# A change to a kernel

A Trainium2 kernel in Tile. Each change is traced through the code before it is run; then its result is given, and at the end why.

## The inputs

From the reference program:

~~~python
D_MODEL = 1024
BATCH = 1
SEQ = 512
DEPTH = 2
CHUNK = 64
N_EVEN = (DEPTH + 1) // 2
N_ODD = DEPTH // 2
D_FF = 2816
DEEPNORM_ALPHA = (2 * DEPTH) ** 0.25
DEEPNORM_BETA = (8 * DEPTH) ** -0.25
LN_EPS = 1e-5
NEG_INF = -1e30
ATT_HEAD_DIM = 64
ATT_WIDTH = 3 * D_MODEL // 4
ATT_HEADS = ATT_WIDTH // ATT_HEAD_DIM
N_PREV_CHUNKS = 8
N_BAND = N_PREV_CHUNKS + 1
REL_CLIP = 128
SSM_WIDTH = D_MODEL - ATT_WIDTH
SSM_GROUP = 16
SSM_GROUPS = SSM_WIDTH // SSM_GROUP
SSM_STATE = 64
DT_MIN = 1e-3
DT_MAX = 1e-1
POOL_WINDOWS = (2, 4, 8, 16)
POOL_WIDTH = D_MODEL // 2
POOL_GROUP = POOL_WIDTH // len(POOL_WINDOWS)
SGU_WIDTH = D_MODEL - POOL_WIDTH
SGU_CHUNK = 128
SGU_HEADS = 4
SGU_HEAD_DIM = SGU_WIDTH // SGU_HEADS
AB_IN = 3 * ATT_WIDTH + SSM_WIDTH
CD_IN = POOL_WIDTH + 2 * SGU_WIDTH
kernel_name = 'hybrid_chunk_causal_encoder'
_first_inputs = setup_inputs
_narrow_inputs = setup_inputs
~~~

The reference program's inputs, by name, type and shape:

~~~text
x: float32 [1, 512, 1024]
ln_g: float32 [2, 3, 1024]
ln_b: float32 [2, 3, 1024]
ffn_w_gate: float32 [2, 2, 1024, 2816]
ffn_w_up: float32 [2, 2, 1024, 2816]
ffn_w_down: float32 [2, 2, 2816, 1024]
ab_w_in: float32 [1, 1024, 2560]
ab_w_out: float32 [1, 1024, 1024]
att_rel_bias: float32 [1, 12, 257]
ssm_a_re: float32 [1, 16, 64]
ssm_a_im: float32 [1, 16, 64]
ssm_log_dt: float32 [1, 16]
ssm_b_re: float32 [1, 16, 64, 16]
ssm_b_im: float32 [1, 16, 64, 16]
ssm_c_re: float32 [1, 16, 16, 64]
ssm_c_im: float32 [1, 16, 16, 64]
ssm_d: float32 [1, 256]
ssm_w_glu: float32 [1, 256, 256]
ssm_b_glu: float32 [1, 256]
cd_w_in: float32 [1, 1024, 1536]
cd_w_out: float32 [1, 1024, 1024]
pool_w: float32 [1, 4, 128, 128]
pool_scale: float32 [1, 512]
sgu_ln_g: float32 [1, 512]
sgu_ln_b: float32 [1, 512]
sgu_w_s: float32 [1, 4, 128, 128]
sgu_b_s: float32 [1, 4, 128]
~~~

## The kernel

This version passes the check below. Parts that the changes do not touch are left out, as marked.

~~~python
import math
from contextlib import contextmanager
from functools import partial
import concourse.bass as bass
import concourse.tile as tile
from concourse import mybir
from concourse.masks import make_identity
from concourse._compat import with_exitstack
F32 = mybir.dt.float32
F32R = mybir.dt.float32r
I32 = mybir.dt.int32
AF = mybir.ActivationFunctionType
ALU = mybir.AluOpType
P = 128
SEQ = 512
D = 1024
NT = SEQ // P
NK = D // P
# ... lines 19 to 23 left out
G = 16
GH = 16
SCH = 8
NC = SEQ // SCH
ALPHA = float(4 ** 0.25)
EPS = 1e-5
RAW = 4
# ... lines 31 to 44 left out
class Trunk:
    def __init__(self, ctx, tc):
# ... lines 47 to 59 left out
        self.ps = ctx.enter_context(tc.tile_pool(name="psum", bufs=8, space=bass.MemoryType.PSUM))
        self.pending, self.mid = [], []
        self.got, self.coming = [], []
        self.dram = ctx.enter_context(tc.tile_pool(name="dram", bufs=1, space=bass.MemoryType.DRAM))
    @contextmanager
    def as_written(self, *engines, after=()):
# ... lines 66 to 68 left out
        start = next(k for k in reversed(range(len(ins))) if ins[k] is last) + 1
# ... lines 70 to 76 left out
    def split(self, src, hi, lo, scale=1.0):
        nc = self.nc
        nc.scalar.activation(out=hi, in_=src, func=AF.Copy, scale=scale)
        if isinstance(scale, float) and scale == 1.0:
            nc.vector.tensor_tensor(out=lo, in0=src, in1=hi.bitcast(F32), op=ALU.subtract)
        else:
            nc.vector.scalar_tensor_tensor(out=lo, in0=src, scalar=scale, in1=hi.bitcast(F32),
                                           op0=ALU.mult, op1=ALU.subtract)
    def load(self, ap, shape):
        if self.got:
            return self.got.pop(0)
        return self.halves(self.fetch(ap, shape), shape)
    def fetch(self, ap, shape):
        raw = self.w.tile([P] + shape, F32, tag="raw", name="raw", bufs=RAW)
        self.nc.sync.dma_start(raw, ap)
        return raw
    def hi_lo(self, shape):
        return [self.w.tile([P] + shape, F32R, tag=n, name=n) for n in ("whi", "wlo")]
    def halves(self, raw, shape):
        hi, lo = self.hi_lo(shape)
        self.split(raw, hi, lo)
        return hi, lo
    def load_next(self):
        if self.coming:
            self.got, got = [], self.got
            got.append(self.load(*self.coming.pop(0)))
            self.got = got
    def mm3(self, ps, ah, al, bh, bl, start, stop, onto=False):
        mm = partial(self.nc.tensor.matmul, skip_group_check=onto)
        mm(ps, ah, bh, start=start, stop=False)
        mm(ps, ah, bl, start=False, stop=False)
        mm(ps, al, bh, start=False, stop=stop)
    def to_xt(self, t, src, hs=(0, 1)):
        for h in hs:
# ... lines 111 to 114 left out
            pv = p.rearrange("p (j c) -> p j c", j=4)
            self.split(pv, self.xh[:, 4 * h:4 * h + 4, t * P:(t + 1) * P],
                       self.xl[:, 4 * h:4 * h + 4, t * P:(t + 1) * P])
    def rstd(self, var, scale, eps):
        nc = self.nc
        v = self.sm.tile([P, 2], F32, name="rs")
# ... lines 121 to 131 stand in the diff
            self.add_to(z[:, h * 512:(h + 1) * 512], p, yscale, s[:, h:h + 1])
        self.ln_rest(t, z, s, (p0, p1), g, b, out, spill, keep)
    def add_to(self, zz, p, scale, total=None):
        self.nc.vector.scalar_tensor_tensor(out=zz, in0=p, scalar=scale, in1=zz, op0=ALU.mult, op1=ALU.add,
                                            **({} if total is None else {"accum_out": total}))
    def ln_rest(self, t, z, s, junk, g, b, out=None, spill=None, keep=False):
        nc = self.nc
        nmu = s[:, 2:3]
        nc.vector.scalar_tensor_tensor(out=nmu, in0=s[:, 0:1], scalar=s[:, 1:2], in1=self.cst[:, 1:2],
                                       op0=ALU.add, op1=ALU.mult)
# ... lines 142 to 148 stand in the diff
        if out is not None:
            for h in range(2):
                c = slice(h * 512, h * 512 + 512)
                nc.vector.scalar_tensor_tensor(out=n[:, c], in0=n[:, c], scalar=rs, in1=b[:, c], op0=ALU.mult, op1=ALU.add)
                nc.sync.dma_start(out[:, c], n[:, c])
            return
        nc.vector.scalar_tensor_tensor(out=n, in0=n, scalar=rs, in1=b, op0=ALU.mult, op1=ALU.add)
        def finish():
            self.to_xt(t, n)
            to = n if spill is not None and not keep else z
            nc.scalar.activation(out=to, in_=n, func=AF.Copy, scale=ALPHA)
            if spill is not None:
                nc.sync.dma_start(spill[t], to)
# ... lines 162 to 165 left out
    def cols(self, bks, stat, a=0, b=SEQ):
        for k in range(NK):
            if k == NK // 2 and self.mid:
                self.mid.pop()()
            for bk, f in bks:
                hi, lo = stat(k, f)
                self.mm3(bk[:, a:b], hi, lo, self.xh[:, k, a:b], self.xl[:, k, a:b], k == 0, k == NK - 1)
    def load_x(self, x, xt):
        w, sync = self.coming, self.nc.sync.dma_start
        def ask(t, h):
            c = slice(512 * h, 512 * h + 512)
            sync(xt[t][:, c], x[t * P:(t + 1) * P, c])
        raw = []
        for h in range(2):
            raw.append(self.fetch(*w[h]))
            ask(0, h)
            ask(1, h)
        bk = self.bank()
        for i in range(WARM):
            self.nc.tensor.transpose(bk[:, 0:P], self.ident, self.ident)
        order = mybir.EngineType.Activation, mybir.EngineType.DVE
        self.got = [self.hi_lo(w[i][1]) for i in range(4)]
        with self.as_written(*order):
            self.split(raw[0], *self.got[0])
            for t in range(2):
                self.to_xt(t, xt[t], (0,))
        ins = self.nc.cur_bb.bb.instructions
        last = [next(i for i in reversed(ins) if i.engine == e) for e in order]
        half = next(i for i in reversed(ins) if i.engine == mybir.EngineType.PE)
        n = len(ins)
        raw.append(self.fetch(*w[2]))
        sync(xt[2], x[2 * P:3 * P])
        raw.append(self.fetch(*w[3]))
        sync(xt[3], x[3 * P:4 * P])
# ... lines 200 to 202 left out
        got = list(self.got)
        def rest():
            with self.as_written(*order, after=last):
                self.split(raw[1], *got[1])
                for t in range(2):
                    self.to_xt(t, xt[t], (1,))
                for i in (2, 3):
                    self.split(raw[i], *got[i])
        self.mid = [rest]
        for t in range(2, NT):
            self.pending.append(lambda t=t: self.to_xt(t, xt[t]))
    def gated(self, fg, wg, wu, keep=1):
        bk, jobs = {}, []
        for m, W in enumerate((wg, wu)):
            Wv = W.rearrange("(k p) f -> p k f", p=P)
            for f in range(2):
                bk[m, f] = self.bank()
            wt = [self.load(Wv[:, kh * 4:kh * 4 + 4, fg * 256:fg * 256 + 256], [4, 256]) for kh in range(2)]
            jobs.append(([(bk[m, f], f) for f in range(2)],
                         lambda k, f, wt=wt: [w[:, k % 4, f * P:f * P + P] for w in wt[k // 4]]))
            if not self.pending:
                self.cols(*jobs.pop())
        if jobs:
            self.cols(*jobs[0], 0, 256)
            self.flush(keep)
            self.mid = [self.flush] if self.pending else []
            self.cols(*jobs[1], 0, 256)
            for m in range(2):
                self.cols(*jobs[m], 256, SEQ)
        return bk
    def plain(self, bk, at, tiles):
        for f in range(2):
# ... lines 235 to 254 stand in the diff
        tq = [pool.tile([P, 2, 4, 256], F32R, tag=f"t{i}", name=f"t{i}") for i in range(4)]
        def whole(out, i, j):
            q = [x[:, 4 * i:4 * i + 4, 256 * j:256 * j + 256].bitcast(F32) for x in (self.xh, self.xl)]
            tt(out=out, in0=q[0], in1=q[1], op=ALU.add)
        def minus(out, a, b):
            tt(out=out, in0=a, in1=b, op=ALU.subtract)
        def keep(i, src):
            self.split(src, tq[i][:, 0], tq[i][:, 1])
# ... lines 263 to 277 left out
    def gated7(self, fg, wg, wu, tq, at, hb, tile):
        tt, act = self.nc.vector.tensor_tensor, self.nc.scalar.activation
        shape = [4, 256]
        X, Y, V, Z = (self.bank() for _ in range(4))
        a11, a12, a21, a22 = (self.fetch(W.rearrange("(k p) f -> p k f", p=P)[:, 4 * kh:4 * kh + 4, fg * 256:fg * 256 + 256],
                                         shape) for W in (wg, wu) for kh in range(2))
        def xq(i, j):
            return [x[:, 4 * i:4 * i + 4, 256 * j:256 * j + 256] for x in (self.xh, self.xl)]
        def part(bk, w, b, start=True):
            for r in range(2):
                for k in range(4):
                    c = slice((1 - r) * P, (2 - r) * P)
                    self.mm3(bk[:, r * 256:r * 256 + 256], w[0][:, k, c], w[1][:, k, c], b[0][:, k], b[1][:, k],
                             start and r == k == 0, k == 3, True)
        w1 = self.halves(a11, shape)
        w2 = self.halves(a12, shape)
        s1 = tile("b11", shape)
        tt(out=s1, in0=a21, in1=a22, op=ALU.add)
        w5 = self.halves(s1, shape)
        part(X, w1, xq(0, 0))
        g = [at.tile([P, SEQ], F32, name="th") for _ in range(2)]
        act(out=g[0], in_=X, func=AF.Copy)
        tt(out=a21, in0=a11, in1=a21, op=ALU.subtract)
        tt(out=a11, in0=s1, in1=a11, op=ALU.subtract)
        w6 = self.halves(a11, shape)
        part(Y, w2, xq(1, 0))
        tt(out=a12, in0=a12, in1=a11, op=ALU.subtract)
        w3 = self.halves(a12, shape)
        part(V, w5, [tq[0][:, i] for i in range(2)])
# ... lines 307 to 313 stand in the diff
        w7 = self.halves(a21, shape)
        part(V, w3, xq(1, 1), False)
        tt(out=g[1], in0=g[1], in1=V, op=ALU.add)
        act(out=g[1], in_=g[1], func=AF.Silu)
        part(Z, w4, [tq[3][:, i] for i in range(2)])
        act(out=flat[:, 0:512], in_=Z, func=AF.Copy)
        part(X, w7, [tq[2][:, i] for i in range(2)], False)
# ... lines 321 to 328 stand in the diff
        tt = nc.vector.tensor_tensor
        wv = wd.rearrange("(j two p) d -> two p j d", two=2, p=P)
        b11, b12, b21, b22 = (wv[i][:, :, c:c + 512] for i in range(2) for c in (0, 512))
        units = [js[i:i + 2] for i in range(0, len(js), 2)]
        Y, Z, X, V = ([self.bank() for _ in range(2)] for _ in range(4))
        def part(b, banks, u, w, start, stop, onto=False):
            hi, lo = w
# ... lines 336 to 342 stand in the diff
                self.add_to(xt[2 * half + t][:, col * 512:col * 512 + 512], banks[t], scale)
        held = []
        for u in units:
            shape, rows = [len(u), 512], slice(u[0], u[-1] + 1)
            at_end = u is units[0], u is units[-1]
            w11, w12 = (tile(n, shape) for n in ("b11", "b12"))
            w21 = self.fetch(b21[:, rows], shape)
            p2 = self.halves(w21, shape)
            nc.sync.dma_start(w11, b11[:, rows])
            p1 = self.halves(w11, shape)
            nc.sync.dma_start(w12, b12[:, rows])
            w22 = self.fetch(b22[:, rows], shape)
            t1 = self.w.tile([P] + shape, F32, tag="raw", name="raw", bufs=RAW)
            tt(out=t1, in0=w11, in1=w12, op=ALU.add)
            tt(out=w12, in0=w12, in1=w22, op=ALU.add)
            tt(out=w11, in0=w11, in1=w12, op=ALU.add)
            tt(out=w21, in0=w21, in1=w11, op=ALU.add)
            q4 = self.halves(w21, shape)
            q5 = self.halves(t1, shape)
# ... lines 362 to 368 stand in the diff
        take(X, 0, 0, 0.5)
        take(V, 1, 1, 0.5)
        for u, shape, rows, w11, w12 in held:
# ... lines 372 to 388 stand in the diff
            for t in range(NT):
                part(F, t, hi, lo)
        kept = [(keep or self.load)(wd[F * P:F * P + P], [D]) for F in Fs[-res:]]
        each = each()
        next(each)
        for t in range(NT):
            for h in range(2):
                for r in range(res):
                    part(Fs[-res + r], t, *kept[r], hs=(h,))
                self.flush(1)
            each.send((t, bk[t]))
    def ffn1(self, wg, wu, wd, g_ap, b_ap, spill, fetch, side, cut=5, n7=3, res=4):
        nc, tc = self.nc, self.tc
        n0 = NF // 2 - n7
# ... lines 403 to 409 stand in the diff
                with tc.tile_pool(name="act0", bufs=1, reuse_waits="tile") as a0:
                    act = {f: tiles(a0, f) for f in range(2 * cut)}
                    act.update(last)
                    steps = iter(())
                    for fg in range(n0):
                        if fg == 1:
                            steps = side([a0.tile([P, 2048], F32R if i == LATE - 1 else F32, name=f"side{i}")
                                          for i in range(LATE)])
                        if fg:
                            for _ in zip(range(S5STEPS[fg - 1]), steps):
                                pass
                        self.plain(self.gated(fg, wg, wu, 0), at, [act[2 * fg], act[2 * fg + 1]])
                    for _ in steps:
                        pass
                    xt = fetch()
                    def add():
                        t, p = yield
                        while True:
                            for h in range(2):
                                self.add_to(xt[t][:, h * 512:h * 512 + 512], p[h], 0.5)
                            t, p = yield
                    self.usual(range(2 * cut), act, wd, res, add)
# ... lines 432 to 446 stand in the diff
                        self.load_next()
                    self.ln_tile(t, xt[t], *p, 0.5, g, b, None, spill, True)
                    t, p = yield
            self.usual(Fs, last, wd, res, norm)
    def ffn7(self, xt, wg, wu, wd, g_ap, b_ap, out=None, fetch=None, groups=(3, 3, 3), res=4, sevens=(3, 5, 6, 8, 9)):
        first = [sum(groups[:i]) for i in range(len(groups) + 1)]
        n7 = first[-1]
# ... lines 454 to 471 stand in the diff
                        bk = self.gated(fg, wg, wu)
                        if fg < n7:
                            self.quarters(bk, at, hb)
                    sl = slot()
                    if fg < n7:
# ... lines 477 to 489 stand in the diff
                        next(sums)
                    if fg == 0 and fetch is not None:
                        xt = fetch()
                    if fg + 1 in first:
                        self.seven(list(range(first[first.index(fg + 1) - 1], fg + 1)), slots, xt, wd, held)
            n = [0]
            def keep(rows, shape):
# ... lines 497 to 503 stand in the diff
                g, b = self.ln_params(g_ap, b_ap, ap, "t0")
                t, p = yield
                while True:
                    if t < NT - 1:
                        self.load_next()
# ... lines 509 to 515 stand in the diff
        ba = []
        def part(bk, t, c, h, hi, lo, i):
            sh, sl = stat[c]
            self.mm3(bk, sh[:, t * P:t * P + P], sl[:, t * P:t * P + P], hi, lo, i == 0, i == 7)
        def fetch(grp, h):
            raw = Wv[:, grp[0]:grp[1] + 1, h * 512:h * 512 + 512]
            return self.load(raw, [2, 512])
        nxt = fetch(groups[0], 0)
        yield
        for gi, grp in enumerate(groups):
            hi, lo = nxt
            if gi == 0:
                ba += [self.bank() for _ in range(NT)]
            for i, c in enumerate(grp):
                for t in range(NT):
                    part(ba[t], t, c, 0, hi[:, i], lo[:, i], gi * 2 + i)
                    if i == 1 and t == 0 and gi < 3:
# ... lines 533 to 539 stand in the diff
                hi, lo = kept[gi]
                for i, c in enumerate(grp):
                    part(bb, t, c, 1, hi[:, i], lo[:, i], gi * 2 + i)
                if gi == 1:
                    self.flush(1)
            if t >= NT - 2:
                self.load_next()
            self.ln_tile(t, get_z(t), ba[t], bb, 1.0, g, b, None, spill)
# ... lines 548 to 554 left out
    def vexp(self, x, xc, kf, p):
# ... lines 556 to 559 left out
        ts(out=kf, in0=kf, scalar1=MAGIC, scalar2=None, op0=ALU.subtract)
        stt(out=xc, in0=kf, scalar=-LN2_HI, in1=xc, op0=ALU.mult, op1=ALU.add)
        stt(out=xc, in0=kf, scalar=-LN2_LO, in1=xc, op0=ALU.mult, op1=ALU.add)
        ts(out=p, in0=xc, scalar1=1.0 / math.factorial(8), scalar2=None, op0=ALU.mult)
        for i in range(7, 0, -1):
            stt(out=p, in0=p, scalar=1.0 / math.factorial(i), in1=xc, op0=ALU.add, op1=ALU.mult)
# ... lines 566 to 569 left out
    def s5_prepare(self, pk_ap, slots):
# ... lines 571 to 574 left out
        self.s5d = {n: self.dram.tile([P, G * P], F32, name="s5" + n) for n in ("bh", "bl", "ch", "cl", "th", "tl")}
        self.s5r = [self.dram.tile([P, G * NC], F32, name=f"s5r{i}") for i in range(2)]
        self.us_d = self.dram.tile([SEQ, G * GH], F32, name="us_d")
        tt, ts, stt = nc.vector.tensor_tensor, nc.vector.tensor_scalar, nc.vector.scalar_tensor_tensor
        free = [[t, 0] for t in slots[:-1]]
        def take(*shape):
            n = math.prod(shape)
# ... lines 582 to 591 left out
        are, aim, ldt = (pk[:, i * G:(i + 1) * G] for i in range(3))
# ... lines 593 to 610 left out
        tt(out=m, in0=dt, in1=are, op=ALU.mult)
# ... lines 612 to 614 left out
        tt(out=r, in0=dt, in1=aim, op=ALU.mult)
# ... lines 616 to 621 left out
        tt(out=x2, in0=r, in1=r, op=ALU.mult)
# ... lines 623 to 642 left out
        tt(out=PR[:, :, 1:2], in0=mg.unsqueeze(2), in1=cn.unsqueeze(2), op=ALU.mult)
        tt(out=PI[:, :, 1:2], in0=mg.unsqueeze(2), in1=sn.unsqueeze(2), op=ALU.mult)
# ... lines 645 to 667 left out
        tt(out=den, in0=are, in1=are, op=ALU.mult)
        tt(out=t1, in0=aim, in1=aim, op=ALU.mult)
        tt(out=den, in0=den, in1=t1, op=ALU.add)
        nc.vector.reciprocal(out=den, in_=den)
        tt(out=cr, in0=nr, in1=are, op=ALU.mult)
        tt(out=t1, in0=ni, in1=aim, op=ALU.mult)
        tt(out=cr, in0=cr, in1=t1, op=ALU.add)
        tt(out=cr, in0=cr, in1=den, op=ALU.mult)
        tt(out=ci, in0=ni, in1=are, op=ALU.mult)
        tt(out=t1, in0=nr, in1=aim, op=ALU.mult)
        tt(out=ci, in0=ci, in1=t1, op=ALU.subtract)
        tt(out=ci, in0=ci, in1=den, op=ALU.mult)
        crb = cr.unsqueeze(2).to_broadcast([P, G, GH])
        cib = ci.unsqueeze(2).to_broadcast([P, G, GH])
        V = take(G, GH)
        W = take(G, GH)
        X = take(G, GH)
        z = take(G, GH)
        ts(out=X, in0=bsw, scalar1=sgn, scalar2=None, op0=ALU.mult)
        tt(out=V, in0=bst, in1=crb, op=ALU.mult)
        tt(out=z, in0=X, in1=cib, op=ALU.mult)
        tt(out=V, in0=V, in1=z, op=ALU.subtract)
        tt(out=W, in0=X, in1=crb, op=ALU.mult)
        tt(out=z, in0=bst, in1=cib, op=ALU.mult)
# ... lines 692 to 700 left out
        tt(out=t1, in0=mg, in1=mg, op=ALU.mult)
        tt(out=t2, in0=t1, in1=t1, op=ALU.mult)
        tt(out=self.mag8, in0=t2, in1=t2, op=ALU.mult)
        for _ in range(3):
# ... lines 705 to 758 left out
    def mix_ab(self, W, Wout, rel, wglu, g_ap, b_ap, xspill, spill):
        nc, tc = self.nc, self.tc
        Wv = W.rearrange("(k p) f -> p k f", p=P)
        tt, ts, stt = nc.vector.tensor_tensor, nc.vector.tensor_scalar, nc.vector.scalar_tensor_tensor
        with tc.tile_pool(name="m1", bufs=1, reuse_waits="tile") as m1, \
                tc.tile_pool(name="m2", bufs=2, reuse_waits="tile") as m2:
# ... lines 765 to 779 left out
            def values(r, tiles):
# ... lines 781 to 783 left out
                for t in tiles:
                    bk = self.bank()
                    for k in range(NK):
                        hi, lo = weights[f"v{r}"][k // 4]
# ... lines 788 to 796 left out
            def qk(p, out):
                for nm, sc in (("q", -0.125), ("k", 1.0)):
                    hi, lo = weights[nm + str(p)][0]
# ... lines 800 to 819 left out
            def scores(p, q_h, q_l, k_h, k_l, pr):
                pr += [m2.tile([P, 1280], F32, tag="pr", name="pr") for _ in range(2)]
                sums = [self.sm.tile([P, 4], F32, name="sums") for _ in range(2)]
                mx = [self.sm.tile([P, 4], F32, name="mx") for _ in range(2)]
                for tiles in ((0, 1), (2,), (3,)):
                    banks = [self.bank() for _ in range(2)]
# ... lines 826 to 845 left out
                    for h in range(2):
                        sm = sums[h][:, tiles[0]:tiles[-1] + 1]
                        nc.vector.reciprocal(out=sm, in_=sm)
                        for i in tiles:
                            pi = pr[h][:, off[i]:off[i] + (i + 1) * P]
                            nc.scalar.activation(out=pi, in_=pi, func=AF.Copy, scale=sums[h][:, i:i + 1])
# ... lines 852 to 856 left out
                for _ in range(NSLOTS - 11):
                    yield
            yf = [None]
            def weigh(n, pr):
                p, h = n // 2, n % 2
                if h == 0:
                    yf[0] = m1.tile([P, SEQ], F32, tag="yf", name="yf")
                tmp = m1.tile([P, SEQ], F32, tag="ytmp", name="ytmp")
# ... lines 865 to 871 left out
                for parts in (((0, 0, 512),), ((1, 0, 384),), ((2, 0, 256), (3, 256, 128))):
# ... lines 873 to 876 left out
                    for j, o, w in parts:
                        for i in range(j, NT):
                            nc.tensor.transpose(bk[:, n:n + P], pr[:, off[i] + j * P:off[i] + (j + 1) * P], self.ident)
                            n += P
                    ph = m2.tile([P, SEQ], F32R, tag="ph", name="ph")
                    pl = m2.tile([P, SEQ], F32R, tag="pl", name="pl")
                    self.split(bk[:, :n], ph[:, :n], pl[:, :n])
# ... lines 884 to 888 left out
                mine, other = slice(64 * h, 64 * h + 64), slice(64 - 64 * h, 128 - 64 * h)
                nc.scalar.activation(out=tmp[mine], in_=pv[other], func=AF.Copy)
                tt(out=yf[0][mine], in0=pv[mine], in1=tmp[mine], op=ALU.add)
                if h == 1:
                    y = m1.tile([P, 2, SEQ], F32R, tag="vy", name=f"y{p}", bufs=6)
                    self.split(yf[0], y[:, 0], y[:, 1])
                    stat[p] = (y[:, 0], y[:, 1])
                yield
            def s5_in(tiles):
                hl = weights["us"]
                for t in tiles:
                    bk = self.bank()
                    for k in range(NK):
                        hi, lo = hl[k // 4]
                        self.mm3(bk[:, 0:256], self.xh[:, k, t * P:t * P + P], self.xl[:, k, t * P:t * P + P],
                                 hi[:, k % 4], lo[:, k % 4], k == 0, k == NK - 1)
                    ut = m1.tile([P, 256], F32, tag="tg", name="ut", bufs=2)
# ... lines 906 to 912 stand in the diff
                                      self.us_d.rearrange("(c t) d -> c t d", t=SCH)[:, :, j * P:(j + 1) * P])
                nc.scalar.activation(out=z, in_=zt.rearrange("c t (g h) -> c g t h", h=GH), func=AF.Copy)
                yield
                yield
                uv, lv = (x.rearrange("p (j g) c -> p g j c", j=2) for x in (uh, ul))
                for q in range(2):
# ... lines 919 to 922 left out
                    qs = slice(4 * q, 4 * q + 4)
                    self.split(bk.rearrange("p (g j c) -> p g j c", j=2, c=NC), uv[:, qs], lv[:, qs])
                    yield
            def s5_s():
                sh = m1.tile([P, G, NC], F32R, tag="ssh", name="ssh")
                sl = m1.tile([P, G, NC], F32R, tag="ssl", name="ssl")
                for x in (sh, sl):
                    nc.gpsimd.memset(x.bitcast(F32)[:, :, 0:1], 0.0)
                return sh, sl
            def mats(name, gc, tags=None):
                out = []
                for i, x in enumerate("hl"):
                    if tags:
                        t = m1.tile([P, 4, P], F32R, tag=tags[i], name="st" + x)
                    else:
                        t = m2.tile([P, 4, P], F32R, tag="st" + x, name="st" + x)
# ... lines 939 to 942 left out
            def s5_state(j, uh, ul, sh, sl):
                gs = slice(8 * j, 8 * j + 8)
                rc = m1.tile([P, 512], F32, tag="rc", name="rc")
                rs = m1.tile([P, 512], F32, tag="rs", name="rs")
# ... lines 947 to 950 left out
                for q in range(2):
                    bh, bl = m[q]
                    for i in range(4):
                        g = 4 * q + i
                        self.mm3(bk[:, g * NC:(g + 1) * NC], bh[:, i], bl[:, i], uh[:, 8 * j + g], ul[:, 8 * j + g],
# ... lines 956 to 958 left out
                a, b, c = (m1.tile([P, 512], F32, tag="t" + x, name="t" + x) for x in "abc")
                yield
                top, bot = slice(0, 64), slice(64, 128)
# ... lines 962 to 969 left out
                yield from rotate(bk, a, b, ALU.subtract)
# ... lines 971 to 1003 left out
            def s5_turn(z, gth, banks):
                for q in range(2):
# ... lines 1006 to 1009 left out
                    banks.append(src)
                    views = [x.rearrange("p j (c t) -> p t j c", t=SCH)[:, 4 * q:4 * q + 4] for x in gth]
                    self.split(src, *views)
                    yield
            def s5_glu(gh, gl, banks):
                hi, lo = weights["glu"]
                yh = m1.tile([P, 2, SEQ], F32R, tag="ssh", name="ybh")
                yl = m1.tile([P, 2, SEQ], F32R, tag="ssl", name="ybl")
                for j in range(2):
                    bk = self.bank()
                    for k in range(2):
                        self.mm3(bk, hi[:, k, j * P:(j + 1) * P], lo[:, k, j * P:(j + 1) * P], gh[:, k], gl[:, k],
# ... lines 1022 to 1024 left out
                    th = m1.tile([P, 512], F32, tag="tg", name="th5", bufs=2)
                    nc.scalar.activation(out=th, in_=bk, func=AF.Tanh, scale=0.25, bias=self.bg[:, j:j + 1])
                    tv = th.rearrange("p (c t) -> p t c", t=SCH)
                    for q in range(2):
                        tq = tv[:, 4 * q:4 * q + 4]
                        stt(out=tq, in0=tq, scalar=1.0, in1=banks[q][:, :, j], op0=ALU.add, op1=ALU.mult)
                    self.split(th, yh[:, j], yl[:, j], 0.25)
                    stat[6 + j] = (yh[:, j], yl[:, j])
                    yield
            stat = [None] * 8
            def every(g):
                for _ in g:
# ... lines 1037 to 1050 left out
            u = [m1.tile([P, G, NC], F32R, tag=t, name=t) for t in ("uh", "ul")]
# ... lines 1052 to 1056 left out
            for i, _ in enumerate(qk(0, cur)):
                if i == 13:
                    next(su)
            every(su)
            every(values(0, (3,)))
            ask_qk(0, 1)
            def get_z(t):
# ... lines 1064 to 1070 stand in the diff
                    ss.extend(s5_s())
                    yield from s5_state(0, *u, *ss)
                    yield from values(1, (0, 1))
                if p == 1:
                    yield from s5_state(1, *u, *ss)
                    yield from values(1, (2, 3))
                    ask_out(0, 0)
                if p == 2:
                    ys.append(m1.tile([P, SCH, P], F32, tag="sz", name="sz"))
# ... lines 1080 to 1084 left out
                if p == 4:
                    yield from values(2, (2, 3))
                    gth.extend(m1.tile([P, 2, SEQ], F32R, tag=t, name="g" + t) for t in ("uh", "ul"))
                    yield from s5_turn(ys[0], gth, banks)
                    glu.append(s5_glu(*gth, banks))
                    for _ in range(2):
                        next(glu[0])
                        yield
                    next(proj)
                    yield
                if p == 5:
                    yield from glu[0]
                    for _ in zip(range(28), proj):
# ... lines 1098 to 1104 left out
            def ask_glu():
                weights["glu"] = self.load(wglu.rearrange("(k p) f -> p k f", p=P), [2, 256])
            ahead[4, 5] = (ask_glu,)
            def pair(p, cur):
                pr = []
                yield from scores(p, *cur, pr)
                a, b = (weigh(2 * p + h, pr[h]) for h in range(2))
                for _ in range(3):
                    next(a)
                    yield
                for _ in range(2):
# ... lines 1116 to 1118 left out
                for _ in b:
                    yield
            with self.as_written(mybir.EngineType.PE):
                for p in range(NPAIR):
# ... lines 1123 to 1126 left out
                    for _ in pair(p, cur):
# ... lines 1128 to 1141 left out
    def mix_cd(self, W, Wout, pool_w, pool_s, ln2, wsT, b_s, xt, g_ap, b_ap):
        nc, tc = self.nc, self.tc
        Wv = W.rearrange("(k p) f -> p k f", p=P)
        tt, ts, stt = nc.vector.tensor_tensor, nc.vector.tensor_scalar, nc.vector.scalar_tensor_tensor
        PAD = 16
        with tc.tile_pool(name="n1", bufs=1, reuse_waits="tile") as n1, \
                tc.tile_pool(name="n2", bufs=2, reuse_waits="tile") as n2:
            wv = [self.load(Wv[:, kq * 2:kq * 2 + 2, 1024:1536], [2, 512]) for kq in range(4)]
            bks = [self.bank() for _ in range(NT)]
            for t in range(NT):
                if t >= 2:
                    self.flush(NT - 1 - t)
                for k in range(NK):
                    hi, lo = wv[k // 2]
# ... lines 1156 to 1195 left out
            stat = []
            def cols(c0):
                hi, lo = self.load(Wv[:, :, c0:c0 + P], [NK, P])
# ... lines 1199 to 1203 left out
            def pool_in(g, bk):
                w = 2 << g
                a = pad[0]
                nc.scalar.activation(out=a[:, PAD:], in_=bk, func=AF.Copy)
                cur = a
                for i in range(g + 1):
                    d = 1 << i
                    nx = pad[1 + i % 2]
                    tt(out=nx[:, PAD:], in0=cur[:, PAD:], in1=cur[:, PAD - d:PAD + SEQ - d], op=ALU.add)
                    cur = nx
                m = n2.tile([P, SEQ], F32, tag="pm", name="pm")
                stt(out=m[:, w - 1:], in0=cur[:, PAD + w - 1:], scalar=1.0 / w, in1=a[:, PAD + w - 1:],
                    op0=ALU.mult, op1=ALU.subtract)
                tt(out=m[:, 0:w - 1], in0=cur[:, PAD:PAD + w - 1], in1=inv[:, 0:w - 1], op=ALU.mult)
                tt(out=m[:, 0:w - 1], in0=m[:, 0:w - 1], in1=a[:, PAD:PAD + w - 1], op=ALU.subtract)
                mh = n2.tile([P, SEQ], F32R, tag="mh", name="mh")
                ml = n2.tile([P, SEQ], F32R, tag="ml", name="ml")
                self.split(m, mh, ml)
                pooled[g] = (mh, ml)
            def result(i, src, scale):
                yh = n1.tile([P, SEQ], F32R, name=f"yh{i}")
                yl = n1.tile([P, SEQ], F32R, name=f"yl{i}")
                self.split(src, yh, yl, scale)
                stat.append((yh, yl))
            def pool_out(g):
                bk = self.bank()
                self.mm3(bk, pwh[:, g], pwl[:, g], *pooled[g], True, True)
                result(g, bk, psc[:, g:g + 1])
            def gate_in(h, bk):
                u = n2.tile([P, SEQ], F32, tag="v", name="u")
                tmp = n2.tile([P, SEQ], F32, tag="vt", name="vt")
                self.gelu2(bk, u, tmp)
                ug[h] = u
            def gate_out(h):
                sv = self.bank()
                for n in range(NT):
                    self.mm3(sv[:, n * P:(n + 1) * P], vh[n][:, h * P:(h + 1) * P], vl[n][:, h * P:(h + 1) * P],
# ... lines 1241 to 1254 left out
            pool_out(2)
            gate_in(1, cols(5 * P))
            pool_out(3)
            gate_out(0)
            gate_in(2, cols(6 * P))
            gate_out(1)
# ... lines 1261 to 1267 stand in the diff
                      cd_in, cd_out, pool_w, pool_s, sgu_ln, wsT, b_s, out):
    k = Trunk(ctx, tc)
    s0 = [k.dram.tile([P, D], F32, name=f"s0_{t}") for t in range(NT)]
    s1 = [k.dram.tile([P, D], F32, name=f"s1_{t}") for t in range(NT)]
    def first(*Ws):
        k.coming = []
        for W, c0, n in Ws:
            Wv, w = W.rearrange("(k p) f -> p k f", p=P), 1024 // n
            k.coming += [(Wv[:, i * w:i * w + w, c0:c0 + n], [w, n]) for i in range(8 // w)]
    with tc.tile_pool(name="xa", bufs=1, reuse_waits="tile") as xa:
        def x_tiles():
            pairs = [xa.tile([P, 2, D], F32, tag=f"x{i}", name=f"x{i}") for i in range(2)]
            return [pairs[t // 2][:, t % 2] for t in range(NT)]
        def x_again():
            xt = x_tiles()
            for t in range(NT):
                tc.nc.sync.dma_start(xt[t], x[t * P:(t + 1) * P])
                tc.nc.scalar.activation(out=xt[t], in_=xt[t], func=AF.Copy, scale=ALPHA)
            return xt
        def side(slots):
            return k.s5_prepare(s5pk, [xa.tile([P, 2048], F32, tag=f"x{i}", name=f"xs{i}") for i in range(2)] + slots)
        first((wg[0, 0], 0, 256), (wu[0, 0], 0, 256))
        k.load_x(x, x_tiles())
        first((ab_in, 2 * AW, 256))
        k.ffn1(wg[0, 0], wu[0, 0], wd[0, 0], ln_g[0, 0], ln_b[0, 0], s0, x_again, side)
    first((wg[0, 1], 0, 256))
    k.mix_ab(ab_in, ab_out, rel, w_glu, ln_g[0, 1], ln_b[0, 1], s0, s1)
    with tc.tile_pool(name="xb", bufs=1, reuse_waits="tile") as xb:
        xt = [xb.tile([P, D], F32, name=f"xb{t}") for t in range(NT)]
        def x_back():
            for t in range(NT):
                tc.nc.sync.dma_start(xt[t], s1[t])
            return xt
        first((wg[1, 0], 0, 256), (wu[1, 0], 0, 256))
        k.ffn7(xt, wg[0, 1], wu[0, 1], wd[0, 1], ln_g[0, 2], ln_b[0, 2], fetch=x_back)
        first((cd_in, 1024, 512))
        k.ffn7(xt, wg[1, 0], wu[1, 0], wd[1, 0], ln_g[1, 0], ln_b[1, 0])
        first((wg[1, 1], 0, 256))
        k.mix_cd(cd_in, cd_out, pool_w, pool_s, sgu_ln, wsT, b_s, xt, ln_g[1, 1], ln_b[1, 1])
        k.ffn7(xt, wg[1, 1], wu[1, 1], wd[1, 1], ln_g[1, 2], ln_b[1, 2], out=out)
def _layout(i):
    import numpy as np
    idx = np.clip(128 + np.arange(P)[:, None] - np.arange(256)[None, :], -128, 128) + 128
    are, aim = (np.tile(i[n][0].T, (2, 1)) for n in ("ssm_a_re", "ssm_a_im"))
# ... lines 1312 to 1314 left out
    dcol = np.tile(i["ssm_d"][0].reshape(G, GH).T, (SCH, 1))
# ... lines 1316 to 1318 left out
    return {
        "x": i["x"][0], "ln_g": i["ln_g"], "ln_b": i["ln_b"],
        "wg": i["ffn_w_gate"], "wu": i["ffn_w_up"], "wd": i["ffn_w_down"],
# ... lines 1322 to 1346 left out
~~~

## The check

Each version is built for the chip and then run in the instruction-level simulator with its race detector on. The run must end, and the outputs must be finite and agree with the reference within bounds. A version can fail by a data race, a semaphore race, a deadlock, NaN or inf, wrong values, a read of memory that it has not written, or a refusal by the build. The simulator fills memory that was never written with NaN and refuses most reads of bytes that still belong to an earlier tile. Tile gives a tile its slot at its first write; tiles of one tag take their slots in the order in which the code first writes them, while other ready work may be reordered; a deadlock over slots is found when the kernel is built.

## Change 1, to the kernel above

~~~diff
--- before.py
+++ after.py
@@ -121,11 +121,15 @@
         nc.gpsimd.tensor_scalar(out=v[:, 0:1], in0=var, scalar1=scale, scalar2=eps, op0=ALU.mult, op1=ALU.add)
         nc.gpsimd.tensor_tensor(out=v[:, 1:2], in0=v[:, 0:1], in1=self.cst[:, 0:1], op=ALU.pow)
         return v[:, 1:2]
-    def ln_params(self, g_ap, b_ap, pool, tag=None):
-        gb = pool.tile([P, 2, D], F32, **({"tag": tag} if tag else {}), name="lngb")
-        for i, ap in enumerate((g_ap, b_ap)):
-            self.nc.sync.dma_start(gb[:, i], ap.partition_broadcast(P))
-        return gb[:, 0], gb[:, 1]
+    def ln_params(self, g_ap, b_ap, pool=None, tag=None):
+        if pool:
+            gb = pool.tile([P, 2, D], F32, tag=tag, name="lngb")
+            g, b = gb[:, 0], gb[:, 1]
+        else:
+            g, b = (self.w.tile([P, D], F32, tag="raw", name=n, bufs=RAW) for n in ("lng", "lnb"))
+        self.nc.sync.dma_start(g, g_ap.partition_broadcast(P))
+        self.nc.sync.dma_start(b, b_ap.partition_broadcast(P))
+        return g, b
     def ln_tile(self, t, z, p0, p1, yscale, g, b, out=None, spill=None, keep=False):
         s = self.sm.tile([P, 6], F32, name="st")
         for h, p in enumerate((p0, p1)):
@@ -142,7 +146,7 @@
         for h, p in enumerate(junk):
             nc.scalar.activation(out=p, in_=z[:, h * 512:(h + 1) * 512], func=AF.Square, bias=nmu,
                                  accum_out=s[:, 3 + h:4 + h])
-        n = self.w.tile([P, D], F32, tag="raw", name="n", bufs=RAW)
+        n = self.w.tile([P, D], F32, tag="zf", name="zf", bufs=2)
         nc.vector.scalar_tensor_tensor(out=n, in0=z, scalar=nmu, in1=g, op0=ALU.add, op1=ALU.mult)
         nc.gpsimd.tensor_tensor(out=s[:, 5:6], in0=s[:, 3:4], in1=s[:, 4:5], op=ALU.add)
         rs = self.rstd(s[:, 5:6], 1.0 / D, EPS)
@@ -235,20 +239,21 @@
             th = at.tile([P, SEQ], F32, name="th")
             self.nc.scalar.activation(out=th, in_=bk[0, f], func=AF.Silu)
             self.nc.vector.tensor_tensor(out=th, in0=th, in1=bk[1, f], op=ALU.mult)
-            self.split(th, *tiles[f])
+            self.split(th.rearrange("p (a c) -> p a c", a=2), *tiles[f])
     def quarters(self, bk, at, hb):
         for f in range(2):
             th = at.tile([P, SEQ], F32, name="th")
             self.nc.scalar.activation(out=th, in_=bk[0, f], func=AF.Silu)
-            self.nc.vector.tensor_tensor(out=hb[:, 0:3:2] if f else hb[:, 1::6], in0=th.rearrange("p (a c) -> p a c", a=2),
+            self.nc.vector.tensor_tensor(out=hb[:, 1 - f::2], in0=th.rearrange("p (a c) -> p a c", a=2),
                                          in1=bk[1, f].rearrange("p (a c) -> p a c", a=2), op=ALU.mult)
     def blocks(self, hb, sl):
         tt = self.nc.vector.tensor_tensor
-        tt(out=hb[:, 3], in0=hb[:, 7], in1=hb[:, 2], op=ALU.subtract)
-        tt(out=hb[:, 5], in0=hb[:, 1], in1=hb[:, 7], op=ALU.subtract)
-        tt(out=hb[:, 4], in0=hb[:, 3], in1=hb[:, 1], op=ALU.subtract)
-        tt(out=hb[:, 6], in0=hb[:, 0], in1=hb[:, 4], op=ALU.add)
-        self.split(hb[:, 0:7], sl[:, 0], sl[:, 1])
+        self.split(hb[:, 0:3], sl[:, 0:3], sl[:, 7:10])
+        tt(out=hb[:, 2], in0=hb[:, 3], in1=hb[:, 2], op=ALU.subtract)
+        tt(out=hb[:, 3], in0=hb[:, 1], in1=hb[:, 3], op=ALU.subtract)
+        tt(out=hb[:, 1], in0=hb[:, 2], in1=hb[:, 1], op=ALU.subtract)
+        tt(out=hb[:, 0], in0=hb[:, 0], in1=hb[:, 1], op=ALU.add)
+        self.split(hb, sl[:, 3:7], sl[:, 10:14])
     def token_sums(self, pool, scratch):
         tt = self.nc.vector.tensor_tensor
         A, B, C = (scratch[:, i * 1024:(i + 1) * 1024].rearrange("p (k c) -> p k c", k=4) for i in range(3))
@@ -307,7 +312,7 @@
         tt(out=g[0], in0=g[0], in1=Y, op=ALU.add)
         act(out=g[0], in_=g[0], func=AF.Silu)
         flat = hb.rearrange("p q c -> p (q c)")
-        act(out=flat[:, 768:1280], in_=V, func=AF.Copy)
+        act(out=flat[:, 512:1024], in_=V, func=AF.Copy)
         w4 = self.halves(a22, shape)
         part(X, w6, [tq[1][:, i] for i in range(2)], False)
         act(out=g[1], in_=X, func=AF.Copy)
@@ -321,8 +326,8 @@
         def two(x):
             return x.rearrange("p (r c) -> p r c", r=2)
         tt(out=hb[:, 0:2], in0=two(X), in1=hb[:, 0:2], op=ALU.subtract)
-        tt(out=hb[:, 2::5], in0=two(X), in1=hb[:, 3:5], op=ALU.add)
-        for h, u in enumerate((hb[:, 0:2], hb[:, 2::5])):
+        tt(out=hb[:, 2:4], in0=two(X), in1=hb[:, 2:4], op=ALU.add)
+        for h, u in enumerate((hb[:, 0:2], hb[:, 2:4])):
             tt(out=u, in0=u, in1=two(g[h]), op=ALU.mult)
     def seven(self, js, slots, xt, wd, tile):
         nc = self.nc
@@ -336,7 +341,7 @@
             for i, j in enumerate(u):
                 for t in range(2):
                     c = slice(t * P, t * P + P)
-                    self.mm3(banks[t], slots[j][:, 0, b, c], slots[j][:, 1, b, c], hi[:, i], lo[:, i],
+                    self.mm3(banks[t], slots[j][:, b, c], slots[j][:, 7 + b, c], hi[:, i], lo[:, i],
                              start and i == 0, stop and i == len(u) - 1, onto)
         def take(banks, half, col, scale):
             for t in range(2):
@@ -362,7 +367,7 @@
             part(0, Y, u, p2, *at_end)
             part(2, Z, u, q4, *at_end)
             part(1, X, u, p1, *at_end)
-            part(3, V, u, q5, *at_end)
+            part(5, V, u, q5, *at_end)
             held.append((u, shape, rows, w11, w12))
         take(Y, 0, 0, 0.5)
         take(Z, 1, 0, 0.5)
@@ -372,17 +377,18 @@
             part(4, X, u, self.halves(w11, shape), False, u is units[-1], True)
         take(X, 0, 1, -0.5)
         for u, shape, rows, w11, w12 in held:
-            part(6, V, u, self.load(b22[:, rows], shape), False, u is units[-1], True)
+            part(3, V, u, self.load(b22[:, rows], shape), False, u is units[-1], True)
         take(V, 0, 1, 0.5)
         for u, shape, rows, w11, w12 in held:
-            part(5, X, u, self.halves(w12, shape), False, u is units[-1], True)
+            part(6, X, u, self.halves(w12, shape), False, u is units[-1], True)
         take(X, 1, 1, -0.5)
         take(X, 1, 0, 0.5)
     def usual(self, Fs, act, wd, res, each, keep=None):
         bk = [[self.bank() for _ in range(2)] for _ in range(NT)]
         def part(F, t, hi, lo, hs=(0, 1)):
             for h in hs:
-                self.mm3(bk[t][h], act[F][0][:, t * P:t * P + P], act[F][1][:, t * P:t * P + P],
+                c = slice(t % 2 * P, t % 2 * P + P)
+                self.mm3(bk[t][h], act[F][0][:, t // 2, c], act[F][1][:, t // 2, c],
                          hi[:, h * 512:h * 512 + 512], lo[:, h * 512:h * 512 + 512], F == Fs[0], F == Fs[-1])
         for F in Fs[:-res]:
             hi, lo = self.load(wd[F * P:F * P + P], [D])
@@ -403,7 +409,7 @@
         with tc.tile_pool(name="act", bufs=1, reuse_waits="tile") as ap, \
                 tc.tile_pool(name="at", bufs=2, reuse_waits="tile") as at:
             def tiles(pool, f):
-                a = pool.tile([P, 2, SEQ], F32R, name=f"act{f}")
+                a = pool.tile([P, 2, 2, SEQ // 2], F32R, name=f"act{f}")
                 return a[:, 0], a[:, 1]
             last = {f: tiles(ap, f) for f in range(2 * cut, 2 * n0)}
             with self.as_written(mybir.EngineType.PE):
@@ -432,15 +438,15 @@
                 with tc.tile_pool(name="act7", bufs=1, reuse_waits="tile") as a7:
                     slots = {}
                     for fg in range(n0, n0 + n7):
-                        slots[fg] = a7.tile([P, 2, 7, 256], F32R, name=f"sl{fg}")
-                        hb = a7.tile([P, 8, 256], F32, tag="hb", name="hb")
+                        slots[fg] = a7.tile([P, 14, 256], F32R, name=f"sl{fg}")
+                        hb = a7.tile([P, 4, 256], F32, tag="hb", name="hb")
                         self.quarters(self.gated(fg, wg, wu), at, hb)
                         self.blocks(hb, slots[fg])
                     self.seven(list(range(n0, n0 + n7)), slots, xt, wd,
                                lambda n, shape: a7.tile([P] + shape, F32, tag=f"{n}_{shape[0]}", name=n))
             Fs = range(2 * cut, 2 * n0)
             def norm():
-                g, b = self.ln_params(g_ap, b_ap, ap)
+                g, b = self.ln_params(g_ap, b_ap)
                 t, p = yield
                 while True:
                     if t >= NT - 2:
@@ -454,18 +460,18 @@
         with self.tc.tile_pool(name="act", bufs=1, reuse_waits="tile") as ap, \
                 self.tc.tile_pool(name="at", bufs=2, reuse_waits="tile") as at:
             slots, act = {}, {}
-            def held(n, shape, dt=F32):
-                return ap.tile([P] + shape, dt, tag=n, name=n, bufs=2)
+            def held(n, shape):
+                return ap.tile([P] + shape, F32, tag=f"{n}_{math.prod(shape)}", name=n)
             def slot():
-                return ap.tile([P, 2, 7, 256], F32R, tag="sl", name="sl", bufs=max(groups))
+                return ap.tile([P, 14, 256], F32R, tag="sl", name="sl", bufs=max(groups))
             with self.as_written(mybir.EngineType.PE):
-                scratch = slot().bitcast(F32).rearrange("p a b c -> p (a b c)")
+                scratch = slot().bitcast(F32).rearrange("p a c -> p (a c)")
                 sums = self.token_sums(ap, scratch)
                 tq = next(sums)
                 for fg in range(NF // 2):
                     by7, hb = fg in sevens, None
                     if by7 or fg < n7:
-                        hb = at.tile([P, 8, 256], F32, tag="hb", name="hb", bufs=1)
+                        hb = at.tile([P, 4, 256], F32, tag="hb", name="hb", bufs=1)
                     if by7:
                         self.gated7(fg, wg, wu, tq, at, hb, held)
                     else:
@@ -477,13 +483,11 @@
                         slots[fg] = sl
                         self.blocks(hb, sl)
                     else:
-                        flat = sl.rearrange("p a b c -> p (a b c)")
                         for f in range(2):
-                            act[2 * fg + f] = [flat[:, i * 1024 + (1 - f) * 512:i * 1024 + (1 - f) * 512 + 512] for i in range(2)]
+                            act[2 * fg + f] = [sl[:, 4 * f + 2 * i:4 * f + 2 * i + 2] for i in range(2)]
                         if by7:
-                            v = flat[:, 0:2048].rearrange("p (i r h c) -> p i r h c", i=2, r=2, h=2)
-                            for h, q in enumerate((hb[:, 0:2], hb[:, 2::5])):
-                                self.split(q, v[:, 0, :, h], v[:, 1, :, h])
+                            for f in range(2):
+                                self.split(hb[:, 1 - f::2], *act[2 * fg + f])
                         else:
                             self.plain(bk, at, [act[2 * fg], act[2 * fg + 1]])
                     if fg < 2:
@@ -497,7 +501,8 @@
                 n[0] += 1
                 if n[0] % 2 == 0:
                     return self.load(rows, shape)
-                w = [held(i, shape, F32R) for i in ("b11", "b12")]
+                w = ap.tile([P, 2] + shape, F32R, tag=f"t{n[0]}", name="kept")
+                w = [w[:, i] for i in range(2)]
                 self.split(self.fetch(rows, shape), *w)
                 return w
             def norm():
@@ -509,7 +514,7 @@
                     self.ln_tile(t, xt[t], *p, 0.5, g, b, None if out is None else out[t * P:(t + 1) * P])
                     t, p = yield
             self.usual(range(2 * n7, NF), act, wd, res, norm, keep)
-    def out_proj(self, W, stat, order, get_z, g_ap, b_ap, pool, spill=None):
+    def out_proj(self, W, stat, order, get_z, g_ap, b_ap, spill=None):
         Wv = W.rearrange("(c p) d -> p c d", p=P)
         groups = [order[i:i + 2] for i in range(0, 8, 2)]
         res = {}
@@ -533,7 +538,7 @@
                         nxt = fetch(groups[gi + 1], 0)
                     yield
         kept = [fetch(grp, 1) for grp in groups]
-        g, b = self.ln_params(g_ap, b_ap, pool)
+        g, b = self.ln_params(g_ap, b_ap)
         for t in range(NT):
             bb = self.bank()
             for gi, grp in enumerate(groups):
@@ -906,7 +911,7 @@
                     nc.scalar.activation(out=ut, in_=bk[:, 0:256], func=AF.Copy)
                     nc.sync.dma_start(self.us_d[t * P:(t + 1) * P], ut)
             def s5_u(uh, ul):
-                zt = m2.tile([P, SCH, P], F32, tag="pr", name="zt")
+                zt = self.w.tile([P, SCH, P], F32, tag="zf", name="zt", bufs=2)
                 z = m1.tile([P, 8, SCH, GH], F32, tag="sz", name="sz")
                 for j in range(2):
                     nc.sync.dma_start(zt[j * NC:(j + 1) * NC],
@@ -1064,7 +1069,7 @@
                 z = m2.tile([P, D], F32, tag="pr", name="z")
                 nc.sync.dma_start(z, xspill[t])
                 return z
-            proj = self.out_proj(Wout, stat, [0, 1, 2, 3, 6, 7, 4, 5], get_z, g_ap, b_ap, m1, spill)
+            proj = self.out_proj(Wout, stat, [0, 1, 2, 3, 6, 7, 4, 5], get_z, g_ap, b_ap, spill)
             ss, ys, gth, banks, glu = [], [], [], [], []
             def others(p):
                 if p == 0:
@@ -1261,7 +1266,7 @@
             gate_in(3, cols(7 * P))
             gate_out(2)
             gate_out(3)
-            for _ in self.out_proj(Wout, stat, list(range(8)), lambda t: xt[t], g_ap, b_ap, n1):
+            for _ in self.out_proj(Wout, stat, list(range(8)), lambda t: xt[t], g_ap, b_ap):
                 pass
 @with_exitstack
 def kernel_body(ctx, tc, x, ln_g, ln_b, wg, wu, wd, ab_in, ab_out, rel, s5pk, w_glu,
~~~

### Trace

1. Hunks in order.
 - `ln_params`: with a pool, one `[P, 2, D]` tile; without, two `[P, D]` tiles in tag "raw" (4 slots).
 - `ln_rest`: `n` moves from "raw" to a "zf" tag with 2 slots.
 - `plain`, `quarters`, `blocks`: `hb` shrinks from 8 to 4 blocks; `sl` becomes 14 blocks, hi in 0–6 and lo in 7–13.
 - `gated7`: V is copied to `flat[:, 512:1024]`; the second half is `hb[:, 2:4]`.
 - `seven`: `slots[j][:, b, c]` and `7 + b`; block numbers 3, 5 and 6 permuted.
 - `usual`: activations read as `[P, 2, 256]`.
 - `ffn1`: shapes; `ln_params` without a pool.
 - `ffn7`: `held` tags by size with the pool's single buffer; new `act` slices; `keep` uses tags t1, t3.
 - `out_proj`: pool argument gone. `zt` moves from "pr" to "zf".

2. `quarters`. Old targets: f=0 to blocks 1 and 7, f=1 to 0 and 2. New `hb[:, 1 - f::2]` on four blocks: f=0 to 1, 3; f=1 to 0, 2. So old 7 is new 3 and the others stay. Each output is `[P, 2, 256]`, matching the rearranged `th` and bank.

3. `blocks`. Let a, b, c, d be hb 0, 1, 2, 3. Old: h3=d−c, h5=b−d, h4=h3−b, h6=a+h4, stored at their own numbers. New: `split(hb[:, 0:3], sl[:, 0:3], sl[:, 7:10])` saves a, b, c first. Then hb2=d−c (old 3); hb3=b−d, with d still original (old 5); hb1=hb2−b (old 4); hb0=a+hb1 (old 6). Each result overwrites only an operand that later lines no longer need. The last split puts old 6, 4, 3, 5 at sl 3, 4, 5, 6 and the lows at 10–13.
 Could the overwrite of `hb[:, 2]` overtake ACT's read in the first split? They are accesses of one tile, and Tile tracks write-after-read and places the semaphores. The in-place operands coincide exactly, and an fp32 `tensor_tensor` has no 2-port mode in the Trainium skill's VectorE page, so the split-halves overlap hazard does not apply.

4. `seven`. Old part 3 (V, q5) is now 5, which holds old 3. Part 4 is unchanged and holds old 4. Old 6 (V, b22) is now 3, which holds old 6. Old 5 (X, w12) is now 6, which holds old 5. Lows at `7 + b` run from 7 to 13, inside 14. All seven agree.

5. `gated7`. Old copy 768:1280 was blocks 3–4, then blocks 2 and 7 = X + blocks 3–4. New copy 512:1024 is blocks 2–3, updated in place. `flat[:, 0:512]` is blocks 0–1, disjoint. In `part`, r=0 takes columns `(1 - r) * P`, so r=0 is f=1: block 2 is f=1 and block 3 is f=0 of the second token half, the layout of step 2. The extent 1024 equals the four-block tile.

6. Plain activations. `act[2 * fg + f]` is sl 4f..4f+1 for hi and 4f+2..4f+3 for lo: 0–1, 2–3, 4–5, 6–7, disjoint and below 14. By-seven groups split `hb[:, 1 - f::2]` into them: halves 0 and 1 of f, in order. `plain` writes `th` as two halves of 256. `usual` reads t=0 as half 0, columns 0–127; t=1 as half 0, 128–255; t=2 as half 1, 0–127; t=3 as half 1, 128–255. These are tokens 0–511 in order. In `ffn1`, `a[:, 0]` of `[P, 2, 2, 256]` has the same shape. The stationary slices are contiguous 128 columns of F32R, all written by `split`.

7. `held` with a single buffer. `seven` on three js has units of 2 and 1: shapes [2, 512] and [1, 512], tags _1024 and _512. Do the units, both held to the end, share a slot? No, the tags differ. `gated7`'s `s1` is [4, 256], tag b11_1024, shared with `w11` of unit 0. At fg=5, `s1` is last read by the a11 subtraction, before that group's `w11` DMA. At fg=6, `s1` waits for fg=5's `halves(w11, shape)`, which is written earlier. Every wait points back in written order, so a stall but no cycle.

8. `keep` tags. `res=4` and `Fs = range(18, 22)`, so n runs 1–4, with t1 and t3 taken at n=1 and 3. `tq` is `[P, 2, 4, 256]`: 8192 bytes, equal to `[P, 2, D]`. `token_sums(ap, scratch)` is handed the same pool. The last reader of `tq` is `gated7` at fg=9, and `usual` is written after fg=10, so the slot is released before the new write. t0 goes to `ln_params` as before. `w[:, i]` is `[P, D]`, as `usual` slices it.

9. "raw" carrying g and b. In `ffn1`, `kept` is loaded before `next(each)`, so those raw tiles are consumed by splits written earlier. Then g and b hold two slots until `ln_tile(3)`, and `load_next` at t=2 and t=3 needs one each, released after its split: at most 4. In `out_proj` g and b come after `kept`, and no yield follows, so no other generator can insert a fetch between g/b and the last `ln_tile`. Later stages' fetches come afterwards and wait only for DVE reads of g and b. Closed.

10. "zf" with two slots. `n` lives until `finish`, which is queued on lines left out; `flush(1)` is read as running all but one. t=0 leaves one pending. t=1 flushes to 1 and then adds one: 2. t=2 flushes `finish(0)` before `ln_tile(2)` needs a slot; t=3 flushes `finish(1)`. The maximum is two. The remaining two run in the next stage. Does `zt` come before they are flushed? `zt` reads `us_d`, which `s5_in` fills from `self.xh` of all tokens, and those columns are written by the `finish` calls. They must therefore already be written in code before `zt`. In `mix_cd`, `flush(NT - 1 - t)` reaches 0 at t=3, ahead of `out_proj`. With `out` given, `n` is freed by its own DMA.
 `zt` is SCH·P = 1024 floats, the same 4096 bytes as `n`, and both halves j are loaded before ACT reads it.

11. Space. zf adds 2 × 4096 = 8192 bytes in the long-lived pool. `ffn1`, `mix_ab` and `mix_cd` each lose an 8192-byte `lngb`: zero net (`ffn1` also saves 4096 in `hb`). `ffn7`: `hb` 8192 to 4096 saves 4096; b11/b12 go from 2 × 2 × 4096 = 16384 to 4096 + 4096 + 2048 + 2048 = 12288, saving 4096. Net zero. `sl` stays 14 × 256 × 4 = 14336. No stage grows.

12. Operands and calls. Both `out_proj` calls drop the pool, matching the new signature; `ffn7` still passes `ap, "t0"`. The scratch rearrangement `"p a c -> p (a c)"` gives 3584 columns, and 3072 are used. Strided `hb[:, 1 - f::2]` steps within a partition and inside its row, as the Trainium skill's SBUF page requires of later dims. GpSimd gains no PSUM access.

13. Weighing. The riskiest accesses are the in-place renumbered blocks, closed by the mapping 3↔5↔6 in steps 3 and 4, and the two-slot zf tag, closed by `flush(1)` ahead of each `ln_tile`. The remaining doubt is slot order over left-out lines. No printed line yields a fault; the forecast is that the version passes.

Verdict before the run: it passes the check (chance of passing: 88 in 100).

### Result

The version passed the check. It also gave the right result on a Trainium2 chip.

## Why change 1 passed

A near version deadlocked:

~~~text
DeadlockException: Deadlock detected!
Tile b11_8570 (needed by I-8574, InstActivation from kernel.py::79) is waiting for a slot of tag 'b11_1024' of pool 'act' (bufs=1); all of that tag's slots are held by b11_8558.
Tile whi_8801 (needed by I-8803, InstActivation from kernel.py::79) is waiting for a slot of tag 'whi' (without tag= or offset=, a tile's tag is its name) of pool 'w' (bufs=5); all of that tag's slots are held by whi_8566, whi_8578, whi_8611, whi_8654, whi_8712.
[cut]
~~~

From that version to this one (the hunks that bear on the fault; 8 others are left out):

~~~diff
--- before.py
+++ after.py
@@ -462,8 +461,8 @@
                 self.tc.tile_pool(name="at", bufs=2, reuse_waits="tile") as at:
             slots, act = {}, {}
-            def held(n, shape, dt=F32):
-                return ap.tile([P] + shape, dt, tag=f"{n}_{math.prod(shape)}", name=n)
+            def held(n, shape):
+                return ap.tile([P] + shape, F32, tag=f"{n}_{math.prod(shape)}", name=n)
             def slot():
-                return ap.tile([P, 15, 256], F32R, tag="sl", name="sl", bufs=max(groups))
+                return ap.tile([P, 14, 256], F32R, tag="sl", name="sl", bufs=max(groups))
             with self.as_written(mybir.EngineType.PE):
                 scratch = slot().bitcast(F32).rearrange("p a c -> p (a c)")
@@ -501,5 +502,6 @@
                 if n[0] % 2 == 0:
                     return self.load(rows, shape)
-                w = [held(i, shape, F32R) for i in ("b11", "b12")]
+                w = ap.tile([P, 2] + shape, F32R, tag=f"t{n[0]}", name="kept")
+                w = [w[:, i] for i in range(2)]
                 self.split(self.fetch(rows, shape), *w)
                 return w
~~~

The easiest break is `keep` in `ffn7`. `Fs = range(18, 22)` and `res=4`, so `kept` calls it four times, and n=1 and n=3 take their own tiles. Both stay live together: every token tile's loop reads all four, `part(Fs[-res + r], t, *kept[r], hs=(h,))`, so neither is released until the last `t`.

The near version took both from `held(i, shape, F32R)`, whose tag `f"{n}_{math.prod(shape)}"` gives `b11_1024` twice for shape [1024], in a pool with `bufs=1`. The message names exactly this: b11_8570, written by an activation (`split`), waits for `b11_1024`, held by b11_8558. These are likely n=3 and n=1; whi_8566 and whi_8578 are likely n=2 and n=4, and the blocked whi_8801 a later load.

The line that keeps this version right is `tag=f"t{n[0]}"`: t1 and t3 are separate slots, 8192 bytes each, the size of the `tq` tiles. The `tq` readers end at fg=9, before `usual`.

The kernel before the change was protected by `bufs=2` in `held`. The rule, from the code and the message: two tiles live at once under one tag need two slots.

The trace in hindsight. Step 8 decided it: "t1 and t3 taken at n=1 and 3", in slots whose `tq` readers had ended. It did not say that both tiles live until the last token tile, nor that one shared tag would deadlock, and step 13 ranked the block renumbering and zf as riskier. Step 10 rested on left-out lines: `flush` "is read as running all but one", and where `finish` is queued is not printed. The pass settles that no cycle forms over zf and that the build found space, as steps 10 and 11 expected; the chip's right result agrees with the block mapping of steps 2 to 6.

To carry over. When a tag drops from two buffers to one, or splits by size, list every user of it, helpers such as `keep` included, and count how many of its tiles are live together until a common last reader.
